# A change to a kernel

A Trainium2 kernel in Tile for eight cores. Each change is traced through the code before it is run; then its result is given, and at the end why.

## The inputs

From the reference program:

~~~python
D_MODEL = 1024
BATCH = 1
SEQ = 256
DEPTH = 2
GRID_W = 64
CTX_LEN = 256
HEAD_DIM = 64
A_Q_HEADS = 16
A_KV_HEADS = 4
A_GROUP = A_Q_HEADS // A_KV_HEADS
WINDOW = 128
BLOCK = 128
B_HEADS = D_MODEL // (2 * HEAD_DIM)
N_EXPERTS = 16
N_GROUPS = 4
GROUP_SIZE = N_EXPERTS // N_GROUPS
TOP_K = 2
GROUP_SCORE_K = 2
D_EXPERT = D_MODEL // 2
ROPE_THETA = 10000.0
N_A_LAYERS = (DEPTH + 1) // 2
N_B_LAYERS = DEPTH // 2
DEEPNORM_ALPHA = (2 * DEPTH) ** 0.25
DEEPNORM_BETA = (8 * DEPTH) ** -0.25
LN_EPS = 1e-6
SUBLN_EPS = 1e-5
NEG_INF = -1e30
ATTN_SCALE = HEAD_DIM ** -0.5
kernel_name = "hybrid_swa_diffattn_sharedrouter_moe_dit"
F32 = jnp.float32
_drawn_inputs = setup_float32
def setup_float32(seed: int = 0) -> dict:
    key = jax.random.key(0)
    ks = jax.random.split(key, 22)
    def nrm(k, shape, scale):
        return jax.random.normal(k, shape, F32) * scale
    D = D_MODEL
    qa = A_Q_HEADS * HEAD_DIM
    kva = A_KV_HEADS * HEAD_DIM
    dq = B_HEADS * 2 * HEAD_DIM
    return {
        "x": nrm(ks[0], (BATCH, SEQ, D), 1.0),
        "c": nrm(ks[1], (BATCH, D), 1.0),
        "ctx": nrm(ks[2], (BATCH, CTX_LEN, D), 1.0),
        "c_ctx": nrm(ks[3], (D,), 1.0),
        "w_ada": nrm(ks[4], (DEPTH, D, 6 * D), 0.5 * D ** -0.5),
        "b_ada": nrm(ks[5], (DEPTH, 6 * D), 0.02),
        "wqkv_a": nrm(ks[6], (N_A_LAYERS, D, qa + 2 * kva), D ** -0.5),
        "wo_a": nrm(ks[7], (N_A_LAYERS, qa, D), qa ** -0.5 * DEEPNORM_BETA),
        "sink_a": nrm(ks[8], (N_A_LAYERS, A_Q_HEADS), 0.5),
        "wqkv_b": nrm(ks[9], (N_B_LAYERS, D, 3 * dq), D ** -0.5),
        "wo_b": nrm(ks[10], (N_B_LAYERS, dq, D), dq ** -0.5 * DEEPNORM_BETA),
        "lambda_b": nrm(ks[11], (N_B_LAYERS, 4, HEAD_DIM), 0.1),
        "subln_b": 1.0 + nrm(ks[12], (N_B_LAYERS, 2 * HEAD_DIM), 0.02),
        "ln_attn_g": 1.0 + nrm(ks[13], (DEPTH, D), 0.02),
        "ln_attn_b": nrm(ks[14], (DEPTH, D), 0.02),
        "ln_ffn_g": 1.0 + nrm(ks[15], (DEPTH, D), 0.02),
        "ln_ffn_b": nrm(ks[16], (DEPTH, D), 0.02),
        "w_router": nrm(ks[17], (D, N_EXPERTS), D ** -0.5),
        "router_bias": nrm(ks[18], (N_EXPERTS,), 0.01),
        "w_gate": nrm(ks[19], (DEPTH, N_EXPERTS, D, D_EXPERT), D ** -0.5),
        "w_up": nrm(ks[20], (DEPTH, N_EXPERTS, D, D_EXPERT), D ** -0.5),
        "w_down": nrm(ks[21], (DEPTH, N_EXPERTS, D_EXPERT, D), D_EXPERT ** -0.5 * DEEPNORM_BETA),
    }
def setup_float32(seed=0):
    import zlib
    import numpy as np
    out = dict(_drawn_inputs(seed))
    spreads = {}
    factors = {'b_ada': 3.048,
     'sink_a': 43.319,
     'lambda_b': 5.329,
     'subln_b': 113.424,
     'router_bias': 2.817}
    for name, (base, spread) in spreads.items():
        noise = np.random.default_rng([zlib.crc32(name.encode()), seed]).standard_normal(out[name].shape)
        drawn = base * np.exp(spread * noise) if base else spread * noise
        out[name] = __import__('jax').numpy.asarray(drawn.astype(out[name].dtype))
    for name, factor in factors.items():
        out[name] = (out[name] * factor).astype(out[name].dtype)
    return out
def setup_inputs():
    return {k: jnp.asarray(v).astype(jnp.bfloat16) for k, v in setup_float32(0).items()}
~~~

## The kernel

This version passes the check below. Parts that the changes do not touch are left out, as marked.

~~~python
import math
import numpy as np
import ml_dtypes
import concourse.bass as bass
from concourse.dve_ops import TENSOR_TENSOR_REDUCE
from concourse import mybir
BF = mybir.dt.bfloat16
F32 = mybir.dt.float32
ALU = mybir.AluOpType
ACTF = mybir.ActivationFunctionType
AX = mybir.AxisListType
GROUPS = [list(range(8))]
ALL = ("core_a", "core_b", "hbm")
ALPHA = 4.0 ** 0.25
LN_EPS = 1e-6
SUBLN_EPS = 1e-5
LAM_INIT = 0.8 - 0.6 * math.exp(-0.3)
SCALE = 0.125
NOSYNC = mybir.DependencyInfo(mybir.DependencyClass.NoSync, mybir.DependencyReason.DATA)
SYNC = mybir.DependencyInfo(mybir.DependencyClass.Sync, mybir.DependencyReason.DATA)
def input_shard_spec():
    return {
        "c": (None, ALL),
        "c_ctx": (ALL,),
        "w_ada": (None, ALL, None),
        "w_gate": (None, ALL, None, None),
        "w_up": (None, ALL, None, None),
        "w_down": (None, ALL, None, None),
    }
# ... lines 30 to 52 left out
    return np.concatenate(cols, axis=1).astype(bf), -sel.reshape(128, 512).astype(bf)
def kernel(tc, ins, outs):
    nc = tc.nc
    P = 128
    out = outs[0]
    eng = {"n": 0}
    with tc.sbuf_pool(name="sb", bufs=1) as sb, tc.sbuf_pool(name="wk", bufs=2) as wk, \
            tc.psum_pool(name="pp", bufs=8) as pp:
        def ps(shape, dtype=F32):
            return pp.tile(shape, dtype, name="ps", tag="ps")
        def T(name, shape, dtype=BF, tag=None):
            return sb.tile(shape, dtype, name=name, tag=tag or name)
        def W(name, shape, dtype=BF):
            return wk.tile(shape, dtype, name=name, tag=name)
        def evac(o, i):
            eng["n"] += 1
            if eng["n"] % 2:
                return nc.scalar.copy(o, i)
            return nc.vector.tensor_copy(o, i)
        def bcast(o, i, stream, **pat):
            with tc.collective(replica_groups=GROUPS, shared_outs=[o], sems=1, stream=stream) as cc:
                (recv,) = cc.sems
                cc.remote_dma_broadcast_einops(o, i, remote_sem=recv, **pat)
                cc.wait_inc(recv, 16, acquire=[o])
        window = [None]
        def load(dst, src):
            d = nc.sync.dma_start(dst, src)
            if window[0] is not None:
                tc.add_manual_dep(d.ins, window[0].ins.name, SYNC, reason="load window")
            return d
        def over(ap, axis, shape):
            return ap.unsqueeze(axis).to_broadcast(shape)
        pid = nc.partition_id()
        def after(late, early, info=NOSYNC):
            tc.add_manual_dep(late.ins, early.ins.name, info, reason="order")
        zz = T("zz", [P, 512])
# ... lines 89 to 98 left out
        def warm(n, cols=512, behind=None):
            w = ps([P, 512])
            for _ in range(n):
                mm = nc.tensor.matmul(w[:, 0:cols], zz[:, 0:128], zz[:, 0:cols], start=True, stop=True)
                if behind is not None:
                    after(mm, behind)
# ... lines 105 to 110 left out
        ident, swap, cosT, sinT, upper, ones, onesD = k(0), k(1), k(2, 2), k(4, 2), k(6), k(7), k(8)
# ... lines 112 to 134 left out
        def load_wo(l, src):
            for n in range(2):
                load(wo[l][n][:], src[n * 512:(n + 1) * 512, :].rearrange("(c p) f -> p c f", p=P))
        def load_ex(dst, src):
            load(dst[:], src.rearrange("(c p) f -> p c f", p=P))
# ... lines 140 to 167 left out
        parts = {}
        def mods_send(name, l, s0, s1, send=True):
            n = s1 - s0
            pm = ps([P, n, 2])
            for s in range(n):
                mm = nc.tensor.matmul(pm[:, s, :], wadas[l][:, (s0 + s) * 128:(s0 + s + 1) * 128], sc[:], start=True, stop=True)
                if s == n // 2:
                    cp = mm
            if not send:
                return lambda: mods_bcast(name, n, pm)
            return mods_bcast(name, n, pm), cp
        def mods_bcast(name, n, pm):
            part = T(name + "p", [P, n * 2])
            parts[name] = nc.scalar.copy(part[:], pm[:].rearrange("p s a -> p (s a)"))
            every = T(name + "e", [P, 8, n * 2], tag={"m0": "nr2", "m1": "nr1", "m2": "m2e"}[name])
            bcast(every[:], part[:], name, repeat="R p f -> S p R f")
            return every
        def mods_sum(every, l, s0, s1):
            n = s1 - s0
            red = ps([P, n, 2])
            for r in range(8):
                mm = nc.tensor.matmul(red[:].rearrange("p s a -> p (s a)"), ident, every[:, r, :], start=r == 0, stop=r == 7)
            nc.vector.tensor_tensor(modT[:, l, s0:s1, :], red[:], over(badaT[:, l, s0:s1], 2, [P, n, 2]), op=ALU.add)
            return mm
# ... lines 192 to 196 left out
        def x_banks(a):
            banks = {}
            for g in xgroups[a]:
                b = ps([P, len(g), 2, 128], BF)
                for n, c in enumerate(g):
                    banks[c] = b[:, n]
            return banks
        xps = [x_banks(0), None]
        pe = [None]
        def line(f, *a, **kw):
            i = f(*a, **kw)
            if pe[0] is not None:
                after(i, pe[0])
            pe[0] = i
            return i
        def x_transposes(bs, cs=corder):
            for c in cs:
                for b in bs:
                    mm = line(nc.tensor.transpose, xps[b // 2][c][:, b % 2, :], xr[:, b, c * 128:(c + 1) * 128], ident)
# ... lines 216 to 243 left out
        HS = [slice(0, 64), slice(64, 128)]
        def rope(dsts, src, tag, mid=None):
# ... lines 246 to 258 left out
            return mlast[0]
        def max_rows(name, mcol, copy):
            p = ps([2, P], BF)
            line(nc.tensor.transpose, p[:], mcol, ident)
            m = mrows[name]
            copy(m[0:2], p[:])
            return m
# ... lines 266 to 272 left out
        def qk(n, t0):
            d = ps([P, 256])
            for c in corder:
                line(nc.tensor.matmul, d[:], (wq, wkk)[n][:, c, :], hT[:, c, t0:t0 + 256], start=c == corder[0], stop=c == corder[-1])
            return d
        kT, raw = T("kT", [P, 512]), T("raw", [P, 2, 256])
        def row_max(name, tiles):
            mx, mb = T(name + "x", [P, 4], F32), T(name + "b", [P, 2, 2])
            for t, n, s in tiles:
                after(nc.vector.tensor_reduce(mx[:, t:t + n], s, axis=AX.X, op=ALU.max), mlast[0])
            mlast[0] = nc.vector.tensor_tensor(mb[:], mx[:].rearrange("p (h q) -> p h q", h=2), over(sink8[:], 2, [P, 2, 2]), op=ALU.max)
            return mb
        esi = []
        def sink_rows(name, mb):
            p = ps([4, P], BF)
            line(nc.tensor.transpose, p[:], mb[:].rearrange("p h q -> p (h q)"), ident)
            m = mrows[name]
            if name == "mlm":
                nc.scalar.copy(m[0:4], p[:])
            else:
                nc.vector.tensor_copy(m[0:4], p[:])
            ed, es = T(name + "d", [P, 2, 2], F32), T(name + "e", [P, 4], F32)
            nc.gpsimd.tensor_tensor(ed[:], over(sink8[:], 2, [P, 2, 2]), mb[:], op=ALU.subtract)
            esi.append(nc.scalar.activation(es[:], ed[:].rearrange("p h q -> p (h q)"), ACTF.Exp, scale=SCALE))
            return m, es
        oT = T("oT", [P, 8, 2, 32])
        def scores_t(a, kbs):
            sts = []
            for kb in kbs:
                st = ps([P, 2, 2, 128])
                line(nc.tensor.matmul, st[:].rearrange("p h q t -> p h (q t)"), kT[:, kb * 128:(kb + 1) * 128],
                                 qA[:, :, a * 256:a * 256 + 256], start=True, stop=False)
                for h in range(2):
                    if a == 0 and kb < 2:
                        line(nc.tensor.matmul, st[:, h, 1 - kb, :], masks[1 - kb], ident, start=False, stop=False)
                sts.append((kb, st))
            return sts
        pbufs = [T("pT%d" % a, [P, 4 - 2 * a, 4, 128], tag="yo" if a else "xg") for a in range(2)]
        def probs(sts, m, a, n0=()):
            pTb = pbufs[a]
            ptiles = []
            for kb, st in sts:
                for t in range(4):
                    line(nc.tensor.matmul, st[:, t // 2, t % 2, :], selt[:, t, :], m[:], start=False, stop=t == 3)
                pT = pTb[:, len(n0) + len(ptiles)]
                after(nc.scalar.activation(pT.rearrange("p t q -> p (t q)"), st[:].rearrange("p h q t -> p (h q t)"), ACTF.Exp, scale=SCALE), esi[-1])
                ptiles.append((kb, pT))
            return ptiles
        def weigh(name, ptiles, es):
            o = ps([P, 4, 65])
            for t in range(4):
                for n, (kb, pT) in enumerate(ptiles):
                    line(nc.tensor.matmul, o[:, t, :], pT[:, t, :], vA[:, kb, :], start=n == 0, stop=n == len(ptiles) - 1)
            den, on = T(name + "dn", [P, 4], F32), T(name + "on", [P, 2, 2, 64])
            nc.vector.tensor_tensor(den[:], o[:, :, 64], es[:], op=ALU.add)
            nc.vector.reciprocal(den[:], den[:])
            nc.vector.tensor_tensor(on[:].rearrange("p q h d -> p h q d"), o[:, :, 0:64].rearrange("p (h q) d -> p h q d", h=2),
                                    over(den[:].rearrange("p (h q) -> p h q", h=2), 3, [P, 2, 2, 64]), op=ALU.mult)
            return on
        def emit(on, a):
            tp = ps([P, 2, 128], BF)
            for qb in range(2):
                nc.tensor.transpose(tp[:, qb, :], on[:, qb].rearrange("p h d -> p (h d)"), ident)
            if a:
                nc.scalar.copy(oT[:, :, a, :], tp[:].rearrange("p q (s t) -> p (q s) t", t=32))
            else:
                nc.vector.tensor_copy(oT[:, :, a, :], tp[:].rearrange("p q (s t) -> p (q s) t", t=32))
        modulate(0)
        ql = qk(0, 0)
        mlast[1] = nc.scalar.copy(raw[:, 0], ql[:])
        xps[1] = x_banks(1)
        x_transposes((2, 3), xgroups[1][1])
# ... lines 345 to 348 left out
        kl = qk(1, 0)
        nc.scalar.copy(raw[:, 1], kl[:])
        vps = ps([P, 4, 64])
        def project_v(bs):
            for b in bs:
                for c in range(8):
                    line(nc.tensor.matmul, vps[:, b, :], hT[:, c, b * 128:(b + 1) * 128], wv[:, c, :], start=c == 0, stop=c == 7)
        project_v((0, 1))
        roped = rope([(slice(0, P), kT[:, 0:256])], raw[:, 1], "k")
        kc = qk(1, 256)
        nc.scalar.copy(kT[:, 256:512], kc[:])
        project_v((2, 3))
        vA = T("vA", [P, 4, 65])
        nc.gpsimd.memset(vA[:, :, 64:65], 1.0)
        nc.scalar.copy(vA[:, :, 0:64], vps[:])
        tiles, ctiles = [], []
        for h in range(2):
            for qb in range(2):
                s = ps([P, 512])
                line(nc.tensor.matmul, s[:], qA[:, h, qb * 128:(qb + 1) * 128], kT[:], start=True, stop=False)
                cut = 1 - qb
                line(nc.tensor.matmul, s[:, cut * 128:(cut + 1) * 128], ident, masks[qb], start=False, stop=True)
                tiles.append((2 * h + qb, 1, s[:]))
        mbl = row_max("ml", tiles)
        qc = qk(0, 256)
        for h in range(2):
            nc.scalar.copy(qA[HS[h], h, 256:512], qc[HS[h], :])
        stl = scores_t(0, (2, 3))
        for h in range(2):
            s = ps([P, 2, 256])
            for qb in range(2):
                line(nc.tensor.matmul, s[:, qb, :], qA[:, h, 256 + qb * 128:384 + qb * 128], kT[:, 256:512], start=True, stop=True)
            ctiles.append((2 * h, 2, s[:]))
            if h == 0:
# ... lines 383 to 396 left out
        oA = T("oA", [P, 8, 64])
        bcast(oA[:], oT[:].rearrange("p s a t -> p s (a t)"), "oa", rearrange="R p S f -> S p R f")
        e1, _ = mods_send("m1", 0, 16, 48)
        window[0] = parts["m1"]
# ... lines 401 to 413 left out
        def affine(name, which, l, ml, s):
            g, b = prmT[:, which, l, :], prmT[:, which + 1, l, :]
            A, B = T(name + "A", [P, 8, 2], F32), T(name + "B", [P, 8, 2], F32)
            nc.vector.tensor_tensor(A[:], scp[:, ml, s], over(g, 2, [P, 8, 2]), op=ALU.mult)
            nc.vector.tensor_tensor(B[:], scp[:, ml, s], over(b, 2, [P, 8, 2]), op=ALU.mult)
            sh = modT[:, ml, 24 * s:24 * s + 8, :]
            nc.vector.tensor_tensor(B[:], B[:], sh, op=ALU.add)
            return A, B
        aff, ex = [], []
        def expand(n):
            na = (2, 2, 1)[n]
            r = []
            for i in range(2):
                t = T("ax%d%d" % (n, i), [P, 8, na, 32], tag="ax%d%d" % (n % 2, i))
                nc.gpsimd.tensor_copy(t[:], over(aff[n][i][:, :, 0:na], 3, [P, 8, na, 32]))
                r.append(t[:].rearrange("p c a t -> p c (a t)"))
            return r
        def vectors0():
            mods_sum(e1, 0, 16, 48)
            nc.vector.tensor_scalar(scp[:, 0, 1], modT[:, 0, 32:40, :], 1.0, None, op0=ALU.add)
            aff.append(affine("f0", 0, 0, 0, 1))
            ex.append(expand(0))
        late_mods = []
        def vectors1():
            mods_sum(late_mods[0], 1, 0, 48)
            nc.vector.tensor_scalar(scp[:, 1, 0], modT[:, 1, 8:16, :], 1.0, None, op0=ALU.add)
            nc.vector.tensor_scalar(scp[:, 1, 1], modT[:, 1, 32:40, :], 1.0, None, op0=ALU.add)
            aff.extend([affine("f1", 2, 0, 1, 0), affine("f2", 0, 1, 1, 1)])
            ex.append(expand(1))
        aprm = T("aprm", [P, 4, 2, 8], F32)
        nc.vector.tensor_scalar(aprm[:], prmT[:], ALPHA, None, op0=ALU.mult)
        def rsqrt(x_, o):
            nc.scalar.activation(x_, x_, ACTF.Ln)
            nc.scalar.activation(o, x_, ACTF.Exp, scale=-0.5)
        def post_ln(name, delta, gate_s, l, na, A, emit_half, which):
# ... lines 449 to 455 left out
            for h in range(2):
                cs = slice(4 * h, 4 * h + 4)
                nc.vector.tensor_tensor(v(zt[:, cs]), v(delta[h][:]), over(g[:, cs], 3, [P, 4, na, 32]), op=ALU.mult)
                nc.vector.tensor_tensor(v(z[:, cs]), v(zt[:, cs]), axl[:, cs, 0:na, :], op=ALU.add)
                nc.scalar.activation(zq[:, cs], z[:, cs], ACTF.Square)
                for c in range(4 * h, 4 * h + 4):
# ... lines 462 to 465 left out
            mean, msq, rstd = T("mean", [P, nt]), T("msq", [P, nt], F32), T("rstd", [P, nt], F32)
            nc.scalar.copy(mean[:], stm[:])
            nc.scalar.activation(msq[:], stm[:], ACTF.Square)
            zc = T(name + "c", [P, 8, nt], tag="zc")
            za = T(name + "a", [P, 8, nt], tag="zq")
            nc.vector.tensor_tensor(zc[:], z[:], over(mean[:], 1, [P, 8, nt]), op=ALU.subtract)
            nc.vector.scalar_tensor_tensor(rstd[:], stq[:], LN_EPS, msq[:], op0=ALU.add, op1=ALU.subtract)
            nc.vector.tensor_tensor(za[:], zc[:], Ax, op=ALU.mult)
            rb16 = T("rb16", [P, nt], F32)
            rsqrt(rstd[:], rb16[:])
            o = T(name + "o", [P, 8, nt], tag="h2")
            for h in range(2):
                cs = slice(4 * h, 4 * h + 4)
                mi = nc.vector.tensor_tensor(zt[:, cs], za[:, cs], over(rb16[:], 1, [P, 4, nt]), op=ALU.mult)
                if h and name in ("n1", "n3"):
                    after(mi, ai)
                ai = nc.vector.tensor_tensor(o[:, cs], zt[:, cs], Bx[:, cs], op=ALU.add)
                emit_half(h, o)
            def residual(after):
                ax = axl[:, :, 0:na, :].rearrange("p c a t -> p c (a t)")
                t1, t2 = T("nr1", [P, 8, nt], tag="nr1"), T("nr2", [P, 8, nt], tag="nr2")
                i1 = nc.gpsimd.tensor_tensor(t1[:], zc[:], over(rb16[:], 1, [P, 8, nt]), op=ALU.mult)
                tc.add_manual_dep(i1.ins, after.ins.name, SYNC, reason="keep Pool free")
                nc.gpsimd.tensor_tensor(t2[:], t1[:], over(aprm[:, which, l, :], 2, [P, 8, nt]), op=ALU.mult)
                nc.gpsimd.tensor_tensor(ax, t2[:], over(aprm[:, which + 1, l, :], 2, [P, 8, nt]), op=ALU.add)
            return residual
        project_mm = []
        def project(l, o_all, nt, between=None):
            r_ = []
            project_mm.clear()
            for h in range(2):
# ... lines 497 to 502 left out
                r_.append(p)
                if between and not h:
                    between()
            warm(2)
            return r_
        ENG = mybir.EngineType
        widths = [nc.tensor.shape_register(e) for e in range(2)]
        wboth = nc.tensor.shape_register(5)
        wdown = [nc.tensor.shape_register(6 + e) for e in range(2)]
# ... lines 512 to 515 left out
        for t in ths:
            nc.gpsimd.memset(t[:], 0.0)
        vshape = [nc.vector.shape_register(e) for e in range(2)]
        vboth, aboth = nc.vector.shape_register(2), nc.scalar.shape_register(2)
        acts = [T("act%d" % e, [P, 4, 256]) for e in range(2)]
        for t in acts:
            after(nc.gpsimd.memset(t[:], 0.0), parts["m1"], SYNC)
        late = T("late", [P, 2], F32)
        nc.gpsimd.memset(late[0:96], 0.0)
        nc.gpsimd.memset(late[96:128], 1.0)
        def moe(l, na, ln):
            nt = na * 32
            J = nt // 16
            nm = "L%d" % l
            CAP = 160 if l == 0 else 256
            OV = CAP - 128
            hrow = T(nm + "hrow", [nt, 2, 512], tag="hrow")
            hall = T(nm + "hall", [P, 2, J, 512], tag="b1")
            lg = ps([64, 16])
            tps = [ps([64, 4, 128], BF), ps([64, 4, 128], BF)]
            def send_rows(h):
                (nc.scalar.copy if h else nc.vector.tensor_copy)(hrow[:, h], tps[h][0:nt].rearrange("t c f -> t (c f)"))
                bcast(hall[:, h], hrow[:, h], nm + "h%d" % h, repeat="R (p j) f -> S (R p) j f", sizes={"j": J})
            def rows(h, o):
                def logits():
                    for c in range(4 * h, 4 * h + 4):
                        nc.tensor.matmul(lg[0:nt, :], o[:, c, :], wr[:, c, :], start=c == 0, stop=c == 7)
                if h:
                    logits()
                for c in range(4):
                    nc.tensor.transpose(tps[h][0:nt, c, :], o[:, 4 * h + c, :], ident)
                if not h:
                    logits()
                    send_rows(0)
# ... lines 550 to 557 left out
            else:
                warm(14)
            nc.vector.tensor_scalar(tn[0:nt], tn[0:nt], 1.0, None, op0=ALU.add)
            nc.vector.reciprocal(sg[0:nt], tn[0:nt])
            nc.vector.tensor_tensor(bi[0:nt], sg[0:nt], rb[0:nt], op=ALU.add)
            b4 = bi[0:nt].rearrange("t (g h q) -> t g h q", g=4, h=2)
            hi, lo = W("hi", [64, 4, 2], F32), W("lo", [64, 4, 2], F32)
            nc.vector.tensor_tensor(hi[0:nt], b4[:, :, :, 0], b4[:, :, :, 1], op=ALU.max)
            nc.vector.tensor_tensor(lo[0:nt], b4[:, :, :, 0], b4[:, :, :, 1], op=ALU.min)
            m1, m2, t1, t2 = (W("rt%d" % n, [64, 4], F32) for n in range(4))
            nc.vector.tensor_tensor(t1[0:nt], hi[0:nt, :, 0], hi[0:nt, :, 1], op=ALU.min)
            nc.vector.tensor_tensor(t2[0:nt], lo[0:nt, :, 0], lo[0:nt, :, 1], op=ALU.max)
            nc.vector.tensor_tensor(m1[0:nt], hi[0:nt, :, 0], hi[0:nt, :, 1], op=ALU.max)
            nc.vector.tensor_tensor(m2[0:nt], t1[0:nt], t2[0:nt], op=ALU.max)
            nc.vector.tensor_tensor(m1[0:nt], m1[0:nt], m2[0:nt], op=ALU.add)
            gm = W("gm", [64, 1], F32)
            ge, gf, ws = W("ge", [64, 4, 4], F32), W("gf", [64, 4, 4], F32), W("ws", [64, 4, 4], F32)
            g4 = lambda t: t[0:nt].rearrange("t (g q) -> t g q", g=4)
            nc.vector.tensor_reduce(gm[0:nt], m1[0:nt], axis=AX.X, op=ALU.max)
            nc.vector.tensor_tensor(ge[0:nt], g4(bi), over(m2[0:nt], 2, [nt, 4, 4]), op=ALU.is_ge)
            nc.vector.scalar_tensor_tensor(gf[0:nt], over(m1[0:nt], 2, [nt, 4, 4]), gm[0:nt], ge[0:nt], op0=ALU.is_equal, op1=ALU.mult)
            wsum, wrec = W("wsum", [64, 1], F32), W("wrec", [64, 1], F32)
            nc.vector.scalar_tensor_tensor(ws[0:nt], gf[0:nt], 1.0, g4(sg), op0=ALU.mult, op1=ALU.mult, accum_out=wsum[0:nt])
            gsend = nc.vector.reciprocal(wrec[0:nt], wsum[0:nt])
            gates = T(nm + "gates", [nt, 16])
            nc.vector.tensor_scalar(gates[:], ws[0:nt].rearrange("t g q -> t (g q)"), wrec[0:nt], None, op0=ALU.mult)
            gall = T(nm + "gall", [P, J, 2])
            bcast(gall[:], gates[:], nm + "g", rearrange="R (p j) (S e) -> S (R p) j e", sizes={"j": J})
            mk = T(nm + "mk", [P, J, 2])
            window[0] = mki = nc.vector.tensor_scalar(mk[:], gall[:], 0.0, None, op0=ALU.is_gt)
            if l == 0:
                window[0] = gsend
                load(wu[0][0][:, 4:8], wu00[:, 4:8])
                load_ex(wg[0][1], ins["w_gate"][0, 1])
                load_ex(wu[0][1], ins["w_up"][0, 1])
                load_ex(wd[0][0], ins["w_down"][0, 0])
                load_ex(wd[0][1], ins["w_down"][0, 1])
                for n in range(3):
                    load(wb[:, :, n, :], wqkv_b[:, :, bass.ds(sp_pid * 128 + n * 1024, 128)])
                load_wo(1, ins["wo_b"][0])
            cn = ps([1, 2])
            for j in range(J):
                nc.tensor.matmul(cn[:], ones[:, 0:1], mk[:, j, :], start=j == 0, stop=j == J - 1)
            pos = ps([P, J, 2])
            nc.tensor.matmul(pos[:], upper, mk[:], start=True, stop=J == 1)
            for d in range(1, J):
                nc.tensor.matmul(pos[:, d:J, :], ones, mk[:, 0:J - d, :], start=False, stop=d == J - 1)
            warm(4)
            if l == 0:
                late_mods.append(m2_send())
                after(parts["m2"], mki, SYNC)
            pm = W("pm" + nm, [P, J, 2], F32)
            cni = T(nm + "cni", [1, 8], mybir.dt.int32)
            cw = T(nm + "cw", [1, 2], F32)
            nc.vector.tensor_scalar(cni[:, 0:2], cn[:], 1.0, float(CAP), op0=ALU.max, op1=ALU.min)
            nc.vector.tensor_reduce(cni[:, 7:8], cni[:, 0:2], axis=AX.X, op=ALU.max)
            nc.vector.tensor_reduce(cni[:, 6:7], cn[:], axis=AX.X, op=ALU.max)
            nc.vector.tensor_scalar(cw[:], cn[:], 128.5, 255.0, op0=ALU.is_gt, op1=ALU.mult)
            nc.gpsimd.tensor_scalar(cni[:, 2:4], cw[:], 1.0, None, op0=ALU.add)
            pmi = nc.vector.scalar_tensor_tensor(pm[:], pos[:], 1.0, mk[:], op0=ALU.add, op1=ALU.mult)
            pk = T(nm + "pk", [P, J, 2, CAP], tag="pk")
            for j in range(J):
                for e in range(2):
                    en = nc.gpsimd if J == 4 and (j, e) in ((3, 1),) else nc.vector
                    en.tensor_scalar(pk[:, j, e, :], iota1[:, 0:CAP], pm[:, j, e:e + 1], None, op0=ALU.is_equal)
            if l == 0:
                N = 128 * J
                roomA, roomB = T(nm + "roomA", [P, 6144], tag="wada0"), T(nm + "roomB", [P, 6144], tag="wada1")
                ext = roomA[:, 0:8 * N].rearrange("p (c n) -> p c n", c=8)
                gbc, gr = roomA[:, 8 * N:9 * N].rearrange("p (j q) -> p j q", j=J), roomA[:, 9 * N:10 * N]
                xT, acx = roomB[:, 0:8 * N].rearrange("p (c n) -> p c n", c=8), roomB[:, 8 * N:12 * N].rearrange("p (m n) -> p m n", m=4)
                nc.gpsimd.memset(ext[:, :, 0:1], 0.0)
                nc.tensor.move_shape([wext], [[(1, 1)]])
                def past_cap(e):
                    with tc.If(longest > CAP):
                        pA, pB = ps([P, N]), ps([P, N])
                        if e == 0:
                            pt = ps([P, J, 128], BF)
                            for c in range(8):
                                for j in range(J):
                                    nc.tensor.transpose(pt[:, j, :], hall[:, c // 4, j, c % 4 * 128:(c % 4 + 1) * 128], ident)
                                evac(xT[:, c], pt[:].rearrange("p j q -> p (j q)"))
                        for j in range(J):
                            gm_ = W("gmx", [P, 1])
                            nc.vector.scalar_tensor_tensor(gm_[:], pm[:, j, e:e + 1], CAP + 0.5, gall[:, j, e:e + 1], op0=ALU.is_gt, op1=ALU.mult)
                            nc.vector.tensor_copy(gbc[:, j], gm_[:].to_broadcast([P, 128]))
                        pr = pA[:].rearrange("p (j q) -> p j q", j=J)
                        for j in range(J):
                            nc.tensor.matmul(pr[:, j], gbc[:, j], ident, start=True, stop=True)
                        nc.scalar.copy(gr, pA[:])
                        for m in range(4):
                            pg, pu = pA, pB
                            for d, w in ((pg, wg), (pu, wu)):
                                for c in range(8):
                                    nc.tensor.matmul(d[:], w[l][e][:, c, m * 128:(m + 1) * 128], xT[:, c], start=c == 0, stop=c == 7)
                            for n in range(0, N, 256):
                                v_ = lambda t: t.rearrange("p (i n) -> p i n", i=2)
                                silu_mult(ths[n // 256], v_(pg[:, n:n + 256]), v_(pu[:, n:n + 256]), v_(acx[:, m, n:n + 256]), 128, None)
                        for c in range(8):
# ... lines 657 to 659 left out
                            dst = ext[:, c].rearrange("p (q j) -> p j q", j=J)
                            o_, y_, g_ = dst, py[:].rearrange("p (j q) -> p j q", j=J), gr.rearrange("p (j q) -> p j q", j=J)
                            if e == 1:
                                o_ = xT[:, c].rearrange("p (j q) -> p j q", j=J)
                            nc.vector.tensor_tensor(o_, y_, g_, op=ALU.mult)
                            if e == 1:
                                nc.vector.tensor_tensor(dst, dst, o_, op=ALU.add)
                        nc.tensor.move_shape([wext], [[(1, N)]])
            def silu_mult(th, pg, pu, o, n, e):
                th = th[:, :, 0:n]
                a = (lambda t: t) if e is None else (lambda t: t.shape_from_register(pairs[e]))
                nc.scalar.activation(a(th), a(pg), ACTF.Exp, scale=-1.0)
                nc.scalar.activation(a(th), a(th), ACTF.Ln, bias=1.0)
                nc.scalar.activation(a(th), a(th), ACTF.Exp, scale=-1.0)
                for d, b in ((th, pg), (o, pu)):
                    if e is None:
                        nc.vector.tensor_tensor(d, th, b, op=ALU.mult)
                    else:
                        for i in range(2) if n == 256 else (slice(0, 2),):
                            d_, t_, b_ = (x_[:, i].shape_from_register(vshape[e]) for x_ in (d, th, b))
                            nc.vector.custom_op(TENSOR_TENSOR_REDUCE, out=d_, in0=t_, in1=b_, s0=0.0, s1=1.0)
            why = "the vector engine has clamped them"
            regs = lambda a, b, en, lo, hi: nc.values_load_multi_w_load_instructions(
                cni[:, a:b], engines=en, min_val=lo, max_val=hi, skip_runtime_bounds_check_because=why)[1]
            xg = T(nm + "xg", [P, 8, 2, CAP], tag="xg")
            na_ = regs(0, 2, [ENG.Activation], 1, CAP) + regs(7, 8, [ENG.Activation], 1, CAP)
            nc.scalar.move_shape([pairs[0], pairs[1], aboth], [[(1, na_[0]), (256, 2)], [(1, na_[1]), (256, 2)], [(1, na_[2]), (CAP, 2)]])
            nv_ = regs(0, 2, [ENG.DVE], 1, CAP) + regs(7, 8, [ENG.DVE], 1, CAP)
            two = [(256, 2)] * (l == 0)
            nc.vector.move_shape([vshape[0], vshape[1], vboth], [[(1, nv_[0])] + two, [(1, nv_[1])] + two, [(1, nv_[2]), (CAP, 2)]])
            def evac_lists(n, o, i):
                if n % 2 == 0:
                    nc.scalar.activation(o.shape_from_register(aboth), i.shape_from_register(aboth), ACTF.Copy)
                elif l == 0:
                    nc.vector.tensor_scalar(o.shape_from_register(vboth), i.shape_from_register(vboth), 1.0, None, op0=ALU.mult)
                else:
                    for e in range(2):
                        nc.vector.tensor_scalar(o[:, e].shape_from_register(vshape[e]), i[:, e].shape_from_register(vshape[e]), 1.0, None, op0=ALU.mult)
            for ch in range(2):
                px = [ps([P, 2, CAP]) for _ in range(4)]
                for j in range(J):
                    for i in range(4):
                        o_, r_ = px[i][:], pk[:, j]
                        if (ch, j, i) == (0, 1, 0):
                            w_ = regs(0, 2, [ENG.PE], 1, CAP) + regs(7, 8, [ENG.PE], 1, CAP)
                            nc.tensor.move_shape([widths[0], widths[1], wboth], [[(1, w_[0])], [(1, w_[1])], [(1, w_[2]), (CAP, 2)]])
                        if ch or j:
                            o_, r_ = o_.shape_from_register(wboth), r_.shape_from_register(wboth)
                        nc.tensor.matmul(o_, hall[:, ch, j, i * 128:(i + 1) * 128], r_, start=j == 0, stop=j == J - 1)
                for i in range(4):
                    evac_lists(i, xg[:, 4 * ch + i], px[i][:])
            residual(pmi)
            v_ = regs(2, 4, [ENG.PE], 1, 256)
            for e in range(2):
                nc.tensor.move_shape([wover[e], wdown[e]], [[(1, v_[e])], [(1, v_[e]), (256, 2)]])
            gs = ps([P, 4])
            for e in range(2):
                for j in range(J):
                    nc.tensor.matmul(gs[:, e:e + 1], pk[:, j, e, 0:128], gall[:, j, e:e + 1], start=j == 0, stop=j == J - 1)
            for e in range(2):
                for j in range(J):
                    nc.tensor.matmul(gs[:, 2 + e:3 + e], pk[:, j, e, CAP - 128:CAP], gall[:, j, e:e + 1], start=j == 0, stop=j == J - 1)
            tqs = [ps([P, J, 128], BF) for _ in range(4)]
            for e in range(4):
                for j in range(J):
                    nc.tensor.transpose(tqs[e][:, j, :], pk[:, j, e % 2, 0:128] if e < 2 else pk[:, j, e % 2, CAP - 128:CAP], ident)
            if l == 0:
                (longest,) = regs(6, 7, [ENG.PE, ENG.DVE, ENG.Activation], 0, 128 * J)
                past_cap(0)
            def up(e, mp):
                pg, pu = ps([P, 2, 256]), ps([P, 2, 256])
                for d, w in ((pg, wg), (pu, wu)):
                    for i in range(2):
                        m = 2 * mp + i
                        for c in range(8):
                            o_, r_ = d[:, i, 0:CAP], xg[:, c, e, :]
                            o_, r_ = o_.shape_from_register(widths[e]), r_.shape_from_register(widths[e])
                            first.append(nc.tensor.matmul(o_, w[l][e][:, c, m * 128:(m + 1) * 128], r_, start=c == 0, stop=c == 7))
                silu_mult(ths[mp], pg[:, :, 0:CAP], pu[:, :, 0:CAP], acts[e][:, 2 * mp:2 * mp + 2, 0:CAP], CAP, e)
            ysb = T(nm + "ysb", [P, 2, 1024], tag="ysb")
            def down(e):
                for hf in range(2):
                    py = ps([P, 512])
                    for m in range(4):
                        nc.tensor.matmul(py[:], acts[e][:, m, 0:128], wd[l][e][:, m, hf * 512:(hf + 1) * 512], start=m == 0, stop=m == 3)
                    if hf:
                        nc.scalar.activation(ysb[:, e, hf * 512:(hf + 1) * 512], py[:], ACTF.Copy, scale=gsl[:, e:e + 1])
                    else:
                        nc.vector.tensor_scalar(ysb[:, e, hf * 512:(hf + 1) * 512], py[:], gsl[:, e:e + 1], None, op0=ALU.mult)
            first = []
            up(0, 0)
            gsl = T(nm + "gsl", [P, 4], F32)
            after(nc.vector.tensor_copy(gsl[:, 0:2], gs[:, 0:2]), first[0], SYNC)
            if l == 0:
                after(nc.vector.tensor_tensor(gsl[:, 2:4], gs[:, 2:4], late[:], op=ALU.mult), first[0], SYNC)
            else:
                nc.vector.tensor_copy(gsl[:, 2:4], gs[:, 2:4])
            pkT = T(nm + "pkT", [P, 4, P, J], tag="pkT")
            for e in range(4):
                after(evac(pkT[:, e].rearrange("s q j -> s j q"), tqs[e][:]), first[0], SYNC)
            up(0, 1)
            up(1, 0)
            down(0)
            up(1, 1)
            yo = T(nm + "yo", [P, 2, 1024], tag="yo")
            def down_over(e):
                for hf in range(2):
                    py = ps([P, 2, 256])
                    for m in range(4):
                        o_, r_ = py[:], wd[l][e][:, m, hf * 512:(hf + 1) * 512].rearrange("p (a n) -> p a n", a=2)
                        if m:
                            o_, r_ = o_.shape_from_register(wdown[e]), r_.shape_from_register(wdown[e])
                        nc.tensor.matmul(o_, acts[e][:, m, CAP - 128:CAP], r_, start=m == 0, stop=m == 3)
                    src, dst = py[:].rearrange("p a n -> p (a n)"), yo[:, e, hf * 512:(hf + 1) * 512]
                    if hf:
                        nc.scalar.activation(dst, src, ACTF.Copy, scale=gsl[:, 2 + e:3 + e])
                    else:
                        nc.vector.tensor_scalar(dst, src, gsl[:, 2 + e:3 + e], None, op0=ALU.mult)
            down_over(0)
            down_over(1)
            down(1)
            if l == 0:
                past_cap(1)
            rcvs = []
            sndb, rcvb = T(nm + "snd", [P, 2, 8, 4, nt], tag="b2"), T(nm + "rcv", [P, 2, 8, 4 * nt], tag="b3")
            def scat(p, c, e):
                y_ = ysb[:, e] if e < 2 else yo[:, e - 2]
                rhs, o_ = (t.rearrange("p (a n) -> p a n", a=2 - l) for t in
                           (pkT[:, e].rearrange("s q j -> s (q j)"), p[:].rearrange("p s t -> p (s t)")))
                if e >= 2:
                    wo_ = (wdown, wover)[l][e - 2]
                    rhs, o_ = rhs.shape_from_register(wo_), o_.shape_from_register(wo_)
                nc.tensor.matmul(o_, y_[:, c * 128:(c + 1) * 128], rhs, start=e == 0, stop=l == 1 and e == 3)
            for h in range(2):
                snd = sndb[:, h]
                pp4 = [ps([P, 8, nt]) for _ in range(4)]
                for i in range(4):
                    for e in range(2):
                        scat(pp4[i], 4 * h + i, e)
                for i in range(4):
                    for e in (2, 3):
                        scat(pp4[i], 4 * h + i, e)
                    if l == 0:
                        nc.tensor.matmul(pp4[i][:].rearrange("p s t -> p (s t)").shape_from_register(wext), ident,
                                         ext[:, 4 * h + i].shape_from_register(wext), start=False, stop=True)
                    evac(snd[:, :, i, :], pp4[i][:])
                rcv = rcvb[:, h]
                bcast(rcv, snd.rearrange("p s c t -> p s (c t)"), nm + "y%d" % h, rearrange="R p S f -> S p R f")
                rcvs.append(rcv)
            if l == 0:
                vectors1()
            res = []
            for h in range(2):
                p = ps([P, 4, nt])
                for r in range(8):
                    mm = nc.tensor.matmul(p[:].rearrange("p c t -> p (c t)"), ident, rcvs[h][:, r, :], start=r == 0, stop=r == 7)
                    if h == r == 0:
                        window[0] = mm
                res.append(p)
                warm(3 if h else (6, 4)[l])
            if l == 0:
                load_ex(wu[1][0], ins["w_up"][1, 0])
                load(wu[1][1][:, 0:4], wu11[:, 0:4])
            return res
        wu11 = ins["w_up"][1, 1].rearrange("(c p) f -> p c f", p=P)
        p0 = project(0, oA, 64, vectors0)
        p1 = moe(0, 2, lambda rows: post_ln("n0", p0, 2, 0, 2, ex[0], rows, 0))
        ex.append(expand(2))
        hB = T("hB", [P, 8, 8, 64], tag="b1")
        def send_h(h, o):
            bcast(hB[:, 4 * h:4 * h + 4], o[:, 4 * h:4 * h + 4, :], "hB%d" % h, repeat="R p c t -> S p c R t")
        residual = post_ln("n1", p1, 5, 0, 2, ex[1], send_h, 2)
        warm(8)
        banks = [(ps([P, 256]), n, t0) for n, t0 in ((0, 0), (1, 0), (1, 32), (2, 0), (2, 32))]
        def qkv(b, h):
            d, n, t0 = banks[b]
            for c in range(4 * h, 4 * h + 4):
                mm = nc.tensor.matmul(d[:], wb[:, c, n, :], hB[:, c, :, t0:t0 + 32], start=c == 0, stop=c == 7)
            return mm
        for b in range(3):
            mm = line(qkv, b, 0)
            if b == 0:
                window[0] = mm
        kT, raw = T("kTb", [P, 512], tag="kT"), T("rawb", [P, 2, 256], tag="raw")
        mlast[0] = None
        (qp, kp, kc, vl, vc) = (b[0] for b in banks)
        line(qkv, 0, 1)
        nc.scalar.copy(raw[:, 0], qp[:])
        line(qkv, 1, 1)
        nc.scalar.copy(raw[:, 1], kp[:])
        rope([(HS[n], qB[HS[n], n, 0:256]) for n in range(2)], raw[:, 0], "")
        line(qkv, 2, 1)
        roped = rope([(slice(0, P), kT[:, 0:256])], raw[:, 1], "k")
        nc.scalar.copy(kT[:, 256:512], kc[:])
        load(wu[1][1][:, 4:8], wu11[:, 4:8])
        load_ex(wd[1][0], ins["w_down"][1, 0])
# ... lines 856 to 860 left out
        for b, d in ((3, vl), (4, vc)):
            for h in range(2):
                line(qkv, b, h)
            nc.scalar.copy(vTs[:, (b - 3) * 256:(b - 2) * 256], d[:])
        mb = T("mbb", [P, 4])
        for m in range(2):
            for qb in range(2):
                s = ps([P, 512])
                line(nc.tensor.matmul, s[:], qB[:, m, qb * 128:(qb + 1) * 128], kT[:], start=True, stop=True)
                nc.vector.tensor_reduce(mb[:, 2 * m + qb:2 * m + qb + 1], s[:], axis=AX.X, op=ALU.max)
        vB = T("vB", [P, 4, 129], tag="yos")
        nc.gpsimd.memset(vB[:, :, 128:129], 1.0)
        def map_scores(m):
            sts = []
            for kp_ in range(2):
                st = ps([P, 2, 2, 128])
                for i in range(2):
                    kb = 2 * kp_ + i
                    line(nc.tensor.matmul, st[:, i].rearrange("p q t -> p (q t)"), kT[:, kb * 128:(kb + 1) * 128], qB[:, m], start=i == 0, stop=False)
                sts.append(st)
            return sts
        pTb = T("pTb", [P, 2, 4, 2, 128], tag="xg")
        def map_probs(m, sts, mr):
            for kp_, st in enumerate(sts):
                for i in range(2):
                    for qb in range(2):
                        line(nc.tensor.matmul, st[:, i, qb, :], selt[:, qb, :], mr[:], start=False, stop=i == 1 and qb == 1)
                nc.scalar.activation(pTb[:, m, 2 * kp_:2 * kp_ + 2].rearrange("p k q t -> p (k q t)"), st[:].rearrange("p k q t -> p (k q t)"), ACTF.Exp, scale=SCALE)
        cps = []
        st0 = map_scores(0)
        vtt = ps([P, 4, 128], BF)
        for b in range(4):
            line(nc.tensor.transpose, vtt[:, b, :], vTs[:, b * 128:(b + 1) * 128], ident)
        mr0 = max_rows("mr0", mb[:, 0:2], lambda *a: cps.append(nc.scalar.copy(*a)))
        after(nc.scalar.copy(vB[:, :, 0:128], vtt[:]), cps[0])
        st1 = map_scores(1)
        lam = T("lam", [P, 1], F32)
        lt, le = T("lt", [P, 2, 64], F32), T("le", [P, 2], F32)
        lm = nc.gpsimd.tensor_tensor(lt[:], lamb[:, 0:4:2, :], lamb[:, 1:4:2, :], op=ALU.mult)
        after(lm, roped, SYNC)
        for n in range(2):
            ltj = T("ltj", [P, 64], F32)
            nc.scalar.activation(ltj[:], lt[:, n], ACTF.Copy, accum_out=le[:, n:n + 1])
        nc.scalar.activation(le[:], le[:], ACTF.Exp)
        nc.gpsimd.tensor_tensor(lam[:], le[:, 1:2], le[:, 0:1], op=ALU.subtract)
        nc.gpsimd.tensor_scalar(lam[:], lam[:], -LAM_INIT, None, op0=ALU.add)
        residual(roped)
        fx = []
        for i in range(2):
            t = T("fx%d" % i, [P, 8, 32])
            nc.gpsimd.tensor_copy(t[:], over(prmT[:, 2 + i, 1, :], 2, [P, 8, 32]))
            fx.append(t[:])
        map_probs(0, st0, mr0)
# ... lines 914 to 922 left out
        u, osq, on = T("oo", [P, 2, 128], F32, tag="zt"), T("osq", [P, 128], tag="zq"), T("onb", [P, 2, 128])
        d0, osq2 = T("d0b", [P, 2], F32), T("osq2", [P, 128], tag="zqk")
        tp = ps([P, 2, 128], BF)
        for qb in range(2):
            q_ = slice(qb, qb + 1)
            nc.vector.reciprocal(r1[:, q_], o[2 + qb][:, 128:129])
            nc.vector.scalar_tensor_tensor(rl[:, q_], o[qb][:, 128:129], lam[:], r1[:, q_], op0=ALU.mult, op1=ALU.mult)
            nc.scalar.copy(d0[:, q_], o[qb][:, 128:129])
            nc.scalar.activation(ep[:, q_], d0[:, q_], ACTF.Square, scale=SUBLN_EPS ** 0.5)
        u1 = T("u1b", [P, 2, 128], F32, tag="zc")
        for qb in range(2):
            q_ = slice(qb, qb + 1)
            nc.vector.tensor_scalar(u1[:, qb], o[2 + qb][:, 0:128], rl[:, q_], None, op0=ALU.mult)
            nc.vector.tensor_tensor(u[:, qb], u1[:, qb], o[qb][:, 0:128], op=ALU.add)
            if qb:
                nc.vector.scalar_tensor_tensor(osq2[:], u[:, qb], 1.0, u[:, qb], op0=ALU.mult, op1=ALU.mult, accum_out=ss[:, q_])
# ... lines 939 to 946 left out
        oB = T("oB", [P, 8, 32], tag="oA")
        bcast(oB[:], oTb[:], "ob", rearrange="R p S f -> S p R f")
        warm(6, behind=pe[0])
        def late_load():
            window[0] = project_mm[0]
            load(wd[1][1][:, 2:4], wd11[:, 2:4])
# ... lines 953 to 957 left out
        def last(h, o):
            for c in range(4):
                nc.tensor.transpose(tps[h][:, c, :], o[:, 4 * h + c, :], ident)
            (nc.scalar.copy if h else nc.vector.tensor_copy)(orow[:, h], tps[h][:].rearrange("t c f -> t (c f)"))
            bcast(oall[:, h], orow[:, h], "fin%d" % h, repeat="R (p j) f -> S (R p) j f", sizes={"j": 2})
            nc.sync.dma_start(out[0].rearrange("(q j) (h f) -> h q j f", j=2, h=2)[h], oall[:, h])
        post_ln("n3", p3, 5, 1, 1, fx, last, None)
~~~

## The check

Each version is built for the chip and then run in the instruction-level simulator with its race detector on. The run must end, and the outputs must be finite and agree with the reference within bounds. A version can fail by a data race, a semaphore race, a deadlock, NaN or inf, wrong values, a read of memory that it has not written, or a refusal by the build. The simulator fills memory that was never written with NaN and refuses most reads of bytes that still belong to an earlier tile. Tile gives a tile its slot at its first write; tiles of one tag take their slots in the order in which the code first writes them, while other ready work may be reordered; a deadlock over slots is found when the kernel is built.

## Change 1, to the kernel above

~~~diff
--- before.py
+++ after.py
@@ -595,9 +595,10 @@
                 for n in range(3):
                     load(wb[:, :, n, :], wqkv_b[:, :, bass.ds(sp_pid * 128 + n * 1024, 128)])
                 load_wo(1, ins["wo_b"][0])
-            cn = ps([1, 2])
+            cnp = ps([P, 2])
+            cn = cnp[0:1]
             for j in range(J):
-                nc.tensor.matmul(cn[:], ones[:, 0:1], mk[:, j, :], start=j == 0, stop=j == J - 1)
+                nc.tensor.matmul(cnp[:], ones, mk[:, j, :], start=j == 0, stop=j == J - 1)
             pos = ps([P, J, 2])
             nc.tensor.matmul(pos[:], upper, mk[:], start=True, stop=J == 1)
             for d in range(1, J):
@@ -609,11 +610,15 @@
             pm = W("pm" + nm, [P, J, 2], F32)
             cni = T(nm + "cni", [1, 8], mybir.dt.int32)
             cw = T(nm + "cw", [1, 2], F32)
-            nc.vector.tensor_scalar(cni[:, 0:2], cn[:], 1.0, float(CAP), op0=ALU.max, op1=ALU.min)
+            nc.vector.tensor_scalar(cni[:, 0:2], cn, 1.0, float(CAP), op0=ALU.max, op1=ALU.min)
             nc.vector.tensor_reduce(cni[:, 7:8], cni[:, 0:2], axis=AX.X, op=ALU.max)
-            nc.vector.tensor_reduce(cni[:, 6:7], cn[:], axis=AX.X, op=ALU.max)
-            nc.vector.tensor_scalar(cw[:], cn[:], 128.5, 255.0, op0=ALU.is_gt, op1=ALU.mult)
+            nc.vector.tensor_reduce(cni[:, 6:7], cn, axis=AX.X, op=ALU.max)
+            nc.vector.tensor_scalar(cw[:], cn, 128.5, 255.0, op0=ALU.is_gt, op1=ALU.mult)
             nc.gpsimd.tensor_scalar(cni[:, 2:4], cw[:], 1.0, None, op0=ALU.add)
+            slots = T(nm + "slots", [P, 2])
+            sall = T(nm + "sall", [P, 8, 2])
+            nc.scalar.copy(slots[:], cnp[:])
+            fw = T(nm + "fw", [1, 12], F32)
             pmi = nc.vector.scalar_tensor_tensor(pm[:], pos[:], 1.0, mk[:], op0=ALU.add, op1=ALU.mult)
             pk = T(nm + "pk", [P, J, 2, CAP], tag="pk")
             for j in range(J):
@@ -709,6 +714,14 @@
                 for i in range(4):
                     evac_lists(i, xg[:, 4 * ch + i], px[i][:])
             residual(pmi)
+            bcast(sall[:], slots[:], nm + "n", repeat="R p e -> S p R e")
+            nc.gpsimd.tensor_tensor(fw[:, 0:8], sall[0:1, :, 0], sall[0:1, :, 1], op=ALU.add)
+            for n in (4, 2, 1):
+                nc.gpsimd.tensor_tensor(fw[:, 0:n], fw[:, 0:n], fw[:, n:2 * n], op=ALU.max)
+            nc.gpsimd.tensor_tensor(fw[:, 8:9], slots[0:1, 0:1], slots[0:1, 1:2], op=ALU.add)
+            nc.gpsimd.tensor_tensor(fw[:, 9:10], fw[:, 0:1], fw[:, 8:9], op=ALU.subtract)
+            nc.gpsimd.tensor_scalar(fw[:, 9:10], fw[:, 9:10], 4.0, 1.0, op0=ALU.mult, op1=ALU.add)
+            nc.gpsimd.tensor_scalar(cni[:, 4:5], fw[:, 9:10], 512.0, None, op0=ALU.min)
             v_ = regs(2, 4, [ENG.PE], 1, 256)
             for e in range(2):
                 nc.tensor.move_shape([wover[e], wdown[e]], [[(1, v_[e])], [(1, v_[e]), (256, 2)]])
@@ -789,7 +802,7 @@
                 if e >= 2:
                     wo_ = (wdown, wover)[l][e - 2]
                     rhs, o_ = rhs.shape_from_register(wo_), o_.shape_from_register(wo_)
-                nc.tensor.matmul(o_, y_[:, c * 128:(c + 1) * 128], rhs, start=e == 0, stop=l == 1 and e == 3)
+                return nc.tensor.matmul(o_, y_[:, c * 128:(c + 1) * 128], rhs, start=e == 0, stop=l == 1 and e == 3)
             for h in range(2):
                 snd = sndb[:, h]
                 pp4 = [ps([P, 8, nt]) for _ in range(4)]
@@ -798,7 +811,7 @@
                         scat(pp4[i], 4 * h + i, e)
                 for i in range(4):
                     for e in (2, 3):
-                        scat(pp4[i], 4 * h + i, e)
+                        sl = scat(pp4[i], 4 * h + i, e)
                     if l == 0:
                         nc.tensor.matmul(pp4[i][:].rearrange("p s t -> p (s t)").shape_from_register(wext), ident,
                                          ext[:, 4 * h + i].shape_from_register(wext), start=False, stop=True)
@@ -806,6 +819,12 @@
                 rcv = rcvb[:, h]
                 bcast(rcv, snd.rearrange("p s c t -> p s (c t)"), nm + "y%d" % h, rearrange="R p S f -> S p R f")
                 rcvs.append(rcv)
+            (f_,) = regs(4, 5, [ENG.PE], 1, 512)
+            after(nc.tensor.move_shape([widths[0]], [[(1, f_)]]), sl)
+            w = ps([P, 512])
+            for _ in range(14):
+                sl_ = nc.tensor.matmul(w[:].shape_from_register(widths[0]), zz[:, 0:128], zz[:].shape_from_register(widths[0]), start=True, stop=True)
+                after(sl_, sl)
             if l == 0:
                 vectors1()
             res = []
~~~

### Trace

1. The hunks in order.
   - Hunk 1: the count matmul's output grows from `[1, 2]` to `cnp = ps([P, 2])`, one tile of tag "ps", with stationary operand `ones` instead of one column. `cn = cnp[0:1]` is now an access pattern.
   - Hunk 2: three Vector reads use `cn` without `[:]`. New SBUF tiles are `slots` `[P,2]` bf16, `sall` `[P,8,2]` bf16 and `fw` `[1,12]` fp32, with tags per layer. A Scalar copy fills `slots`.
   - Hunk 3: a broadcast on stream "L0n"/"L1n", then eight Pool instructions ending in `cni[:, 4:5]`.
   - Hunks 4 and 5: `scat` returns its matmul, and `sl` keeps the last one.
   - Hunk 6: a PE register load of `cni[:, 4:5]`, a `move_shape` on `widths[0]`, one more "ps" tile `w`, and 14 matmuls of register-held width.

2. Count matmul. Does row 0 of `cnp` still hold the old count? `ones` is passed whole as a 128-column stationary operand in `nc.tensor.matmul(pos[:, d:J, :], ones, ...)`, and its column 0 was the old stationary operand. Output row 0 is therefore the old sum over partitions of `mk[:, j, :]`. For J=4 the flags are start at j=0 and stop at j=3; for J=2 they are start at j=0 and stop at j=1. The output is 8 bytes per partition in one bank. The `start` matmul covers all four quadrants, so every partition accumulates from an overwrite. `pos` is a separate tile, and under the Trainium skill's "PSUM" page a start clears only its own bank. The counts are unchanged in value.

3. Readers of `cn`. `cnp[0:1]` has shape `[1,2]`, matching `cni[:, 0:2]` and `cw[:]`. No printed `cn[:]` remains. Vector and Scalar both read this bank, which would be a collision if unordered; the tile language serializes two engines on one bank of a tensor. The Scalar read follows writes to all 128 rows, so nothing unwritten enters `slots`.

4. PSUM life of `cnp`. It takes the same place in tag order as the old `cn`. Its last reader is either the `cw` operation or the Scalar copy, and neither waits on a later "ps" tile. The copy needs only the J matmuls and the Vector reads of this bank ahead of it, so the slot returns and no cycle forms.

5. Broadcast shapes. `repeat="R p e -> S p R e"` sends `[128,2]` into `[128,8,2]`. `mods_bcast` has the same form, `"R p f -> S p R f"`, into `[P, 8, n*2]`. All eight R entries are filled, the core's own included, since `mods_sum` adds r=0..7 from such a tile. The receive waits for 16 with `acquire=[o]`, before the Pool reads of `sall`.

6. Could a peer write `sall` while it holds older data? The tags are "L0sall" and "L1sall", each used once, so no earlier tile owns those bytes in that slot. Stream names "L0n" and "L1n" differ from "L0h0", "L0h1", "L0g", "L0y0", "L0y1", "m0", "m1", "m2", "hB0", "oa", "ob" and "fin0". No printed name collides, and each broadcast asks for its own semaphore through `sems=1`.

7. Can the cores wait on each other for ever? A core's send needs `slots`, which needs `cnp`, which needs `mk` from the preceding "g" broadcast. It needs nothing produced by the "n" receive. The broadcast stands before `past_cap(0)`, so a core whose `tc.If(longest > CAP)` branch is taken has its send placed in code ahead of the branch. The body of past_cap is partly left out; its printed lines contain no broadcast. Every core issues the collectives in the same code order. No wait cycle is found.

8. Pool arithmetic, with sums s0..s7 in `fw[0:8]`.
   - n=4: `fw[0:4] = max(fw[0:4], fw[4:8])`.
   - n=2: `fw[0:2]` against `fw[2:4]`.
   - n=1: `fw[0]` against `fw[1]`, leaving the maximum of all eight.
   - Inputs and output coincide exactly on the first operand and are disjoint from the second, so no element is overwritten before its read. Everything is on partition 0, hence one Q7 core, and these chained accesses are tracked as well.
   - `fw[11:12]` and `fw[10:11]` are never written and never read; the first reads of `fw[:, 8:9]` and `fw[:, 9:10]` follow their writes.
   - All operands are SBUF, so Pool's exclusion from PSUM is respected.

9. Range of the register. Does rounding allow a value below 1? bf16 rounds a count such as 257, but the core's own `slots` bytes are the ones sent. `fw[8]` is therefore the same sum as its own s_r, and the maximum includes it. The difference is ≥ 0; times 4 plus 1 is ≥ 1; the `min` with 512 bounds the top. For equal cores the value is 1, and for a skew of 200 it is 801, clipped to 512. All are whole numbers before the int32 write. `regs(4, 5, [ENG.PE], 1, 512)` holds on both sides, and no width is zero.

10. `cni` columns. 0:2 and 7 hold widths, 2:4 the overflow widths, 6 the longest; column 4 had no printed user. The load follows the Pool write through the dependency on `cni[:, 4:5]`.

11. Reuse of `widths[0]`. Could the new `move_shape` overtake `up(0, ...)`, whose matmuls use that register? `sl` ends as h=1, i=3, e=3. Its PSUM group begins with e=0, which reads `ysb[:, 0]` from `down(0)`, which reads `acts[0]`, which both `up(0, 0)` and `up(0, 1)` write. Those matmuls stand ahead of `sl`, and `after(move_shape, sl)` keeps the reload behind them. `scat` uses `wdown`, `wover` and, in layer 0, `wext` is used beside it, not `widths[0]`. The lines defining `wover` and `wext` are left out.

12. Next use of `widths[0]`. Layer 1 sets it again at `(ch, j, i) == (0, 1, 0)` from its own counts, before `up`. Could a layer 0 reload land after that? It would need to fall behind the whole of the second attention, although its inputs are ready before the "y" exchange ends. In layer 1 no later user of the register exists. Within the filler group, a stale width would change only unread values.

13. `w` and the fillers. `w[:]` is 512 fp32, exactly one bank. `zz` is `[P, 512]` and is already the operand of `warm`. The widest filler is 512 columns. Each is start and stop; nobody reads `w`, so a partial write of f columns exposes nothing. The first filler takes a slot after the eight tiles of the two `pp4` lists, whose oldest is freed by `evac`. The filler also waits for the Pool chain: broadcast, reductions. None of these needs a later "ps" tile such as `red` or `res`, so tag order closes without a deadlock.

14. Names. `n`, `w`, `sl`, `f_` and `slots` are local to `moe`; `up` and `past_cap` bind their own `w`, and `evac_lists` has its own `n`. `residual` inside `moe` comes from left-out lines and is untouched. SBUF growth is a few hundred bytes at most over two layers. `after` needs `.ins` on what `move_shape` returns; no printed line uses that return value, and the Trainium skill does not say. The verdict does not rest on it.

15. Weighing. The data path to the outputs is arithmetically unchanged; the additions steer only matmuls whose result is discarded. The riskiest new access is the reload of `widths[0]` while `up` could still use it, and it is closed by `after(nc.tensor.move_shape([[...]]), sl)` together with the chain from `acts[0]` to `sl`. The residual doubt is a build refusal around the reload or the extra register. The forecast is that the version passes.

Verdict before the run: it passes the check (chance of passing: 79 in 100).

### Result

The version was refused by the build.

~~~text
AssertionError: tensor_tensor on nc.gpsimd: max with in0 dt.float32, in1 dt.float32 and out dt.float32 has no Pool-engine datapath: with a floating-point out the Pool engine runs only pow, or add, subtract and mult on floating-point inputs (neuron-cc: NCC_IBIR766 "the Pool engine only supports pow/add/subtract/mult for float TensorTensor", or NCC_IXCG966 / NCC_IXCG083 when in0 is a 32- or 64-bit integer); use nc.vector.tensor_tensor
~~~

## Trying a fix

The message is complete: a Pool tensor_tensor with a floating-point out may run only pow, add, subtract or mult, and here it was given max with in0, in1 and out all float32. Change 1 added `for n in (4, 2, 1)` over `fw`, an F32 tile; its first pass, `fw[:, 0:4]` against `fw[:, 4:8]`, is already refused. The other Pool tensor_tensor lines added use add or subtract and fit the list. Step 8 checked overlap, partitions and memory, but not the operation. The repair must form the same maximum on an engine that has the operation, and the message names `nc.vector`. The closing `min` into `cni[:, 4:5]` is a tensor_scalar, which the message does not judge; it moves too, since Vector already clamps into `cni[:, 0:2]`.

~~~diff
--- before.py
+++ after.py
@@ -718,9 +718,9 @@
             nc.gpsimd.tensor_tensor(fw[:, 0:8], sall[0:1, :, 0], sall[0:1, :, 1], op=ALU.add)
             for n in (4, 2, 1):
-                nc.gpsimd.tensor_tensor(fw[:, 0:n], fw[:, 0:n], fw[:, n:2 * n], op=ALU.max)
+                nc.vector.tensor_tensor(fw[:, 0:n], fw[:, 0:n], fw[:, n:2 * n], op=ALU.max)
             nc.gpsimd.tensor_tensor(fw[:, 8:9], slots[0:1, 0:1], slots[0:1, 1:2], op=ALU.add)
             nc.gpsimd.tensor_tensor(fw[:, 9:10], fw[:, 0:1], fw[:, 8:9], op=ALU.subtract)
             nc.gpsimd.tensor_scalar(fw[:, 9:10], fw[:, 9:10], 4.0, 1.0, op0=ALU.mult, op1=ALU.add)
-            nc.gpsimd.tensor_scalar(cni[:, 4:5], fw[:, 9:10], 512.0, None, op0=ALU.min)
+            nc.vector.tensor_scalar(cni[:, 4:5], fw[:, 9:10], 512.0, None, op0=ALU.min)
             v_ = regs(2, 4, [ENG.PE], 1, 256)
             for e in range(2):
~~~

Vector takes float32 max and writes clamped int32 counts elsewhere in this kernel, so the refusal should go. Pool and Vector now alternate on `fw`, and Tile tracks those accesses. Vector may wait for the broadcast, but each core's send depends on no later Vector result, so no cycle appears. The refusal may have hidden faults behind it: the `.ins` of what `move_shape` returns, the second shape of `widths[0]`, or the extra collective. These weigh more than the engine change. Chance of passing: 66 in 100.

The patched version passed the check.

The run confirms that the build accepts the maximum on Vector and that the version passes; it was not run on a chip. The patch cures the fault: the same maximum is formed on an engine that has the operation. It gives up only the placement on Pool. The need for the `min` move is unproven. The reload of `widths[0]` and the extra collective passed too.

## Why change 1 failed

The rule comes from the message: on Pool, whether a `tensor_tensor` is legal depends on its operation together with its dtypes, and a floating-point output admits no max. Before the change the printed Pool `tensor_tensor` lines used add, subtract and mult, and the routing code took its two-tensor `ALU.max` and `ALU.min` on `nc.vector`, so no printed line met the rule.

On a chip. The build refuses this version, so no program exists and nothing reaches a chip.

The trace in hindsight. Step 8 went wrong. It closed legality with "All operands are SBUF, so Pool's exclusion from PSUM is respected". That tests the memory, not the operation: it assumed that any ALU operation Vector takes is also legal on Pool. The kernel gave a warning: that split of the printed operations between Pool and Vector proves no rule alone, but it marked the max on Pool as a form with no precedent.

Step 15 placed the remaining build doubt on "the reload or the extra register". No shape register is added, as `widths[0]` is reused, and the patched version keeps both that reload and the extra value loaded by `regs(4, 5, [ENG.PE], 1, 512)`. The doubt that step 14 raised over `.ins` on what `move_shape` returns is settled as well, since the patched version passes with that line in place. The data path of steps 2 and 9 holds.

To carry over. When a change adds a Pool `tensor_tensor`, check the operation together with the dtypes: with a floating-point output only pow, or add, subtract and mult on floating-point inputs, are accepted, so a max with such an output belongs on Vector.
